# A change to a kernel

A Trainium2 kernel in Tile for eight cores. Each change is traced through the code before it is run; then its result is given, and at the end why.

## The inputs

From the reference program:

~~~python
D_MODEL = 1024
BATCH = 1
SEQ = 512
DEPTH = 2
N_MIXERS = 2
RMS_EPS = 1e-6
NEG_INF = -1e30
A_HEADS = 16
A_KV_HEADS = 4
A_HEAD_DIM = D_MODEL // A_HEADS
A_WINDOW = 128
A_BLOCK = 128
A_IN = (A_HEADS + 2 * A_KV_HEADS) * A_HEAD_DIM
B_HEADS = 8
B_HEAD_DIM = D_MODEL // B_HEADS
B_CONV = 4
B_CHUNK = 64
B_IN = 4 * D_MODEL + 4 * B_HEADS
N_GROUPS = 4
EXPERTS_PER_GROUP = 8
N_EXPERTS = N_GROUPS * EXPERTS_PER_GROUP
TOP_K = 2
D_EXPERT = D_MODEL // 4
kernel_name = "hybrid_swa_gdn_hmoe_encoder"
_drawn_inputs = setup_float32
def setup_float32(seed: int = 0) -> dict:
    key = jax.random.key(0)
    ks = jax.random.split(key, 24)
    n_a = (DEPTH + 1) // 2
    n_b = DEPTH // 2
    f32 = jnp.float32
    def nrm(k, shape, fan_in):
        return jax.random.normal(k, shape, f32) * fan_in ** -0.5
    def gain(k, shape):
        return 1.0 + 0.02 * jax.random.normal(k, shape, f32)
    dt = jnp.exp(jax.random.uniform(ks[12], (n_b, 2, B_HEADS), f32, math.log(1e-3), math.log(1e-1)))
    return {
        "x": jax.random.normal(ks[0], (BATCH, SEQ, D_MODEL), f32),
        "norm_mix": gain(ks[1], (DEPTH, D_MODEL)),
        "norm_ffn": gain(ks[2], (DEPTH, D_MODEL)),
        "attn_w_in": nrm(ks[3], (n_a, D_MODEL, A_IN), D_MODEL),
        "attn_q_gain": gain(ks[4], (n_a, A_HEAD_DIM)),
        "attn_k_gain": gain(ks[5], (n_a, A_HEAD_DIM)),
        "attn_sink": 0.5 * jax.random.normal(ks[6], (n_a, A_HEADS), f32),
        "attn_w_out": nrm(ks[7], (n_a, A_HEADS * A_HEAD_DIM, D_MODEL), A_HEADS * A_HEAD_DIM),
        "gdn_w_in": nrm(ks[8], (n_b, D_MODEL, B_IN), D_MODEL),
        "gdn_conv": nrm(ks[9], (n_b, B_CONV, 3 * D_MODEL), B_CONV),
        "gdn_a_log": jnp.log(jax.random.uniform(ks[10], (n_b, 2, B_HEADS), f32, 1.0, 16.0)),
        "gdn_dt_bias": dt + jnp.log(-jnp.expm1(-dt)),
        "gdn_o_gain": gain(ks[11], (n_b, B_HEAD_DIM)),
        "gdn_w_out": nrm(ks[13], (n_b, D_MODEL, D_MODEL), D_MODEL),
        "moe_w_group": nrm(ks[14], (DEPTH, D_MODEL, N_GROUPS), D_MODEL),
        "moe_b_group": 0.01 * jax.random.normal(ks[15], (DEPTH, N_GROUPS), f32),
        "moe_w_expert": nrm(ks[16], (DEPTH, D_MODEL, N_EXPERTS), D_MODEL),
        "moe_b_expert": 0.01 * jax.random.normal(ks[17], (DEPTH, N_EXPERTS), f32),
        "moe_w_gate": nrm(ks[18], (DEPTH, N_EXPERTS, D_MODEL, D_EXPERT), D_MODEL),
        "moe_w_up": nrm(ks[19], (DEPTH, N_EXPERTS, D_MODEL, D_EXPERT), D_MODEL),
        "moe_w_down": nrm(ks[20], (DEPTH, N_EXPERTS, D_EXPERT, D_MODEL), D_EXPERT),
    }
def setup_float32(seed=0):
    import zlib
    import numpy as np
    out = dict(_drawn_inputs(seed))
    spreads = {}
    factors = {'attn_k_gain': 2.669, 'gdn_o_gain': 2.962, 'moe_b_group': 2.872, 'attn_sink': 3.303}
    for name, (base, spread) in spreads.items():
        noise = np.random.default_rng([zlib.crc32(name.encode()), seed]).standard_normal(out[name].shape)
        drawn = base * np.exp(spread * noise) if base else spread * noise
        out[name] = __import__('jax').numpy.asarray(drawn.astype(out[name].dtype))
    for name, factor in factors.items():
        out[name] = (out[name] * factor).astype(out[name].dtype)
    return out
def setup_inputs():
    return {k: jnp.asarray(v).astype(jnp.bfloat16) for k, v in setup_float32(0).items()}
~~~

## The kernel

This version passes the check below. Parts that the changes do not touch are left out, as marked.

~~~python
import numpy as np
import concourse.bass as bass
import concourse.tile as tile
from concourse import mybir
F32 = mybir.dt.float32
BF16 = mybir.dt.bfloat16
U32 = mybir.dt.uint32
ACT = mybir.ActivationFunctionType
OP = mybir.AluOpType
AX = mybir.AxisListType
GROUPS = [list(range(8))]
ALL8 = ("core_a", "core_b", "hbm")
DBG = None
I32 = mybir.dt.int32
BRANCH = (mybir.EngineType.PE, mybir.EngineType.Activation, mybir.EngineType.DVE, mybir.EngineType.Pool,
          mybir.EngineType.SP)
D = 1024
EPS = 1e-6
CAPS = (64, 80)
LEVELS = (1, 2, 4, 8, 16, 32)
def input_shard_spec():
    return {
        "moe_w_gate": (None, ALL8, None, None),
        "moe_w_up": (None, ALL8, None, None),
        "moe_w_down": (None, ALL8, None, None),
        "gdn_a_log": (None, None, ALL8),
        "gdn_dt_bias": (None, None, ALL8),
    }
def _tables():
# ... lines 30 to 44 left out
        same = (rr // (2 * n)) == (cc // (2 * n))
# ... lines 46 to 57 left out
    t["iota1"] = np.tile(np.arange(1, 97, dtype=np.float32), (128, 1)).astype(bf)
# ... lines 59 to 62 left out
    t["iota32"] = np.tile(np.arange(32, dtype=np.float32), (128, 1))
# ... lines 64 to 67 left out
    tri2 = np.concatenate([tr, tr], 2).reshape(64, 256)
    t["bfA"] = np.concatenate([t["identb"], np.concatenate([tri2, tri2], 0).astype(bf), t["mincl"].reshape(128, 256), ms.reshape(128, 256).astype(bf), t["iota1"]], 1)
    t["fpA"] = np.concatenate([t["dist"], t["fold"], t["identf"], t["iota32"], t["halfm"], hx], 1).astype(np.float32)
    return t
def kernel(tc, ins, outs):
# ... lines 73 to 77 left out
    with ExitStack() as ctx:
        cp = ctx.enter_context(tc.tile_pool(name="cst", bufs=1))
        wk = ctx.enter_context(tc.tile_pool(name="wk", bufs=1))
        ps = ctx.enter_context(tc.tile_pool(name="ps", bufs=8, space=bass.MemoryType.PSUM))
        apx = ExitStack()
        ap = apx.enter_context(tc.tile_pool(name="att", bufs=1))
        cur = [wk]
        def sb(shape, dt, name, pool=None, **kw):
            return (pool or cur[0]).tile(list(shape), dt, name=name, **kw)
        def pst(shape, dt, name):
            return ps.tile(list(shape), dt, name=name, tag="bank")
        def dbg(name, t):
            if DBG is not None:
                DBG(nc, name, t)
        nc.scalar.preload_act_table_set("natural_log_exp_and_others")
        wz = cp.tile([128, 256], BF16, name="wz")
        nc.vector.memset(wz[:], 0.0)
        def warm(n, src=None):
            pw = pst([128, 256], F32, "warm")
            if src is not None:
                in_order(nc.tensor.matmul(pw[0:src.shape[-1], :], lhsT=src, rhs=wz[:], start=True, stop=True))
            for _ in range(n):
                in_order(nc.tensor.matmul(pw[:], lhsT=wz[:, 0:128], rhs=wz[:], start=True, stop=True))
        order = {}
        def in_order(inst):
            if order:
                if order["last"] is not None:
                    then(order["last"], inst)
                order["last"] = inst
            return inst
        def mmul(o, l, r, first, last):
            return in_order(nc.tensor.matmul(o, lhsT=l, rhs=r, start=first, stop=last))
        xin = ins["x"].rearrange("b s d -> (b s) d")
        XW = sb([128, 4, D], BF16, "XW", ap)
# ... lines 112 to 116 left out
        def const(name, dt, eng):
            a = tabs[name]
            h = nc.inline_tensor(a, name="tab_" + name)
            tl = cp.tile(list(a.shape), dt, name="c_" + name)
            eng.dma_start(out=tl[:], in_=h[:])
            return tl
# ... lines 123 to 127 left out
        iota1 = bfA[:, 896:992]
# ... lines 129 to 131 left out
        for i, nm in enumerate(("attn_q_gain", "attn_k_gain")):
# ... lines 133 to 137 left out
        WA = sb([128, 8, 256], BF16, "WA", ap)
# ... lines 139 to 151 left out
        slope = cp.tile([128, 2], F32, name="slope")
# ... lines 153 to 157 left out
        for dh in range(2):
            nc.sync.dma_start(out=XOb[dh * 64:(dh + 1) * 64, :], in_=xin[bass.ds(pid * 64, 64), dh * 512:(dh + 1) * 512])
        WOUT = sb([128, 8, D], BF16, "WOUT", wk, tag="WO")
        wout = ins["attn_w_out"][0].rearrange("(c p) n -> p c n", p=128)
        for hf in range(2):
# ... lines 163 to 174 left out
        gates = []
        def gate(dst, src):
            gates.append(nc.gpsimd.tensor_copy(dst, src.to_broadcast(list(dst.shape))))
        NOS = mybir.DependencyInfo(mybir.DependencyClass.NoSync, mybir.DependencyReason.DATA)
        def table(name, after, *before):
            pl = nc.scalar.preload_act_table_set(name)
            tc.add_manual_dep(pl.ins, after.ins.name, NOS, reason="act table order")
            return pl
        def after_table(inst, pl):
            tc.add_manual_dep(inst.ins, pl.ins.name, NOS, reason="act table order")
            return inst
        def then(prev, inst):
            tc.add_manual_dep(inst.ins, prev.ins.name, NOS, reason="issue order")
            return inst
        def after_ple(inst, ple):
            return after_table(inst, ple[0]) if ple else inst
        WG, WU, WD = [], [], []
        for l in range(2):
            WG.append(sb([128, 8, 4, 256], BF16, f"WG{l}"))
            WU.append(sb([128, 8, 4, 256], BF16, f"WU{l}"))
        def load_gu(l, es, src=None):
            for W, nm in ((WG, "moe_w_gate"), (WU, "moe_w_up")):
                if src is not None:
                    gate(W[l][0:1, 0, es[0]:es[-1] + 1, 0:1], src)
            for e in es:
                for W, nm in ((WG, "moe_w_gate"), (WU, "moe_w_up")):
                    nc.sync.dma_start(out=W[l][:, :, e, :], in_=ins[nm][l, e].rearrange("(c p) f -> p c f", p=128))
        def load_d(l, es, src=None):
            if len(WD) <= l:
                WD.append(sb([128, 2, 4, D], BF16, f"WD{l}", wk, tag="WD"))
            if src is not None:
                gate(WD[l][0:1, 0, es[0]:es[-1] + 1, 0:1], src)
            for e in es:
                nc.sync.dma_start(out=WD[l][:, :, e, :], in_=ins["moe_w_down"][l, e].rearrange("(c p) f -> p c f", p=128))
        load_gu(0, (0, 1, 2))
        GW = sb([128, 8, 4, 128], BF16, "GW", wk, tag="GW")
        GAB = sb([128, 8, 32], BF16, "GAB")
        gwin = ins["gdn_w_in"][0].rearrange("(c p) n -> p c n", p=128)
        dtb = sb([128, 2, 2], BF16, "dtb")
        lvlt = cp.tile([128, 832], BF16, name="c_lvl")
# ... lines 215 to 218 left out
        nc.sync.dma_start(out=dtb[:, 1, :], in_=ins["gdn_a_log"].rearrange("o d h -> (o d h)").partition_broadcast(128))
        def load_gdn(src):
            gate(GW[0:1, 0, :, 0:1], src)
            gate(GAB[0:1, 0:1, 0:1], src)
            for part in range(4):
                nc.sync.dma_start(out=GW[:, :, part, :], in_=gwin[:, :, bass.ds(pid * 128 + part * 1024, 128)])
            nc.sync.dma_start(out=GAB[:], in_=gwin[:, :, 4096:4128])
            gate(lvlt[0:1, 0:1], src[:, 0, :])
            nc.sync.dma_start(out=lvlt[:], in_=lvl_h[:])
        eps = cp.tile([128, 2], F32, name="eps")
        nc.vector.memset(eps[:, 0:1], EPS)
        nc.vector.memset(eps[:, 1:2], -0.5 * float(np.log(128.0)))
        onesf = cp.tile([128, 128], F32, name="onesf")
        nc.vector.memset(onesf[:], 1.0)
        mhalf = cp.tile([128, 1], F32, name="mhalf")
        nc.vector.memset(mhalf[:], -0.5)
        cola = cp.tile([128, 16], F32, name="cola")
        cols = cp.tile([128, 20], F32, name="cols")
        gmix = [cola[:, 0:8], cola[:, 8:16]]
        gffn = [cols[:, 0:8], cols[:, 8:16]]
        gqk = cp.tile([128, 1], F32, name="gqk")
        def prep_cola():
            pr_ = pst([128, 16], BF16, "prow")
            nc.tensor.transpose(pr_[:], rowa[:], identb[0:16, 0:16])
            nc.vector.tensor_copy(cola[:], pr_[:])
        def prep_cols():
            pr_ = pst([128, 20], BF16, "prow")
            nc.tensor.transpose(pr_[:], rows[:], identb[0:20, 0:20])
            nc.vector.tensor_copy(cols[:], pr_[:])
            nc.vector.scalar_tensor_tensor(out=gqk[:], in0=cols[:, 16:17], scalar=-0.125, in1=cols[:, 17:18], op0=OP.mult, op1=OP.mult)
        WRc = sb([128, 2, 8, 80], BF16, "WRc")
        RB = sb([128, 2, 40], F32, "RB")
        def prep_router():
            WRf = sb([128, 8, 40], F32, "WRf", ap)
            nc.gpsimd.memset(WRf[:], 0.0)
            nc.gpsimd.memset(RB[:], -1e30)
            for l in range(2):
                for c0, c1, o in ((0, 4, 0), (4, 36, 8)):
                    nc.gpsimd.tensor_tensor(out=WRf[:, :, o:o + c1 - c0], in0=WRb[:, l, :, c0:c1],
                                            in1=gffn[l].unsqueeze(2).to_broadcast([128, 8, c1 - c0]), op=OP.mult)
                    nc.gpsimd.tensor_copy(RB[:, l, o:o + c1 - c0], RBb[:, l, c0:c1])
                nc.gpsimd.tensor_copy(WRc[:, l, :, 0:40], WRf[:])
                nc.gpsimd.tensor_tensor(out=WRc[:, l, :, 40:80], in0=WRf[:], in1=WRc[:, l, :, 0:40], op=OP.subtract)
        DG = sb([128, 4, 3, 128], BF16, "DG", wk)
        ccol = cp.tile([128, 12], F32, name="ccol")
        def prep_ccol():
            pcr = pst([128, 12], BF16, "pcr")
            nc.tensor.transpose(pcr[:], crow[:], identb[0:12, 0:12])
            nc.vector.tensor_copy(ccol[:], pcr[:])
        def prep_conv():
            for tap in range(4):
                for part in range(3):
                    i = tap * 3 + part
                    dg = nc.gpsimd.tensor_scalar(out=DG[:, tap, part, :], in0=identb, scalar1=ccol[:, i:i + 1], scalar2=None, op0=OP.mult)
                    tc.add_manual_dep(dg.ins, gates[-1].ins.name, NOS, reason="loads first")
        def square_half(X, ss, hf, nm):
            junk = sb([128, 256], BF16, nm + "_sq", tag="sqjunk", bufs=2)
            return nc.scalar.activation(out=junk[:], in_=X[:, hf * 256:(hf + 1) * 256], func=ACT.Square, accum_out=ss[:, hf:hf + 1])
        def folded_rstd(X, nm):
            ss = sb([128, 2], F32, nm + "_ss")
            for hf in range(2):
                square_half(X, ss, hf, nm)
            return rstd_of(ss, nm)
        def rstd_of(ss, nm):
            p = pst([128, 1], F32, nm + "_pss")
            for hf in range(2):
                mmul(p[:], fold, ss[:, hf:hf + 1], hf == 0, hf == 1)
            v = sb([128, 1], F32, nm + "_v")
            nc.vector.tensor_scalar(out=v[:], in0=p[:], scalar1=EPS, scalar2=None, op0=OP.add)
            r = sb([128, 1], F32, nm + "_r")
            nc.gpsimd.tensor_tensor(out=r[:], in0=v[:], in1=mhalf[:], op=OP.pow)
            return r
        def out_proj(A, W, Xin, name, **kw):
            Xo = sb([128, 512], F32, name, wk, **(kw or dict(tag="Xres", bufs=2)))
            for hf in range(2):
                q = slice(hf * 256, (hf + 1) * 256)
                px = pst([128, 256], F32, "px")
                for p in range(8):
                    for h in range(2):
                        mmul(px[h * 64:(h + 1) * 64, :], A[:, p, :], W[:, p, h * 512 + hf * 256:h * 512 + hf * 256 + 256], p == 0, p == 7)
                nc.vector.tensor_tensor(out=Xo[:, q], in0=Xin[:, q], in1=px[:], op=OP.add)
            return Xo
        def gview(g):
            return g.rearrange("p (dh c) -> p c dh", dh=2).unsqueeze(3).to_broadcast([128, 4, 2, 64])
        def lnexp_rsqrt(dst, src, scale):
            nc.scalar.activation(out=dst, in_=src, func=ACT.Ln, scale=scale, bias=eps[0:dst.shape[0], 0:1])
            nc.scalar.activation(out=dst, in_=dst, func=ACT.Exp, scale=-0.5)
        cur[0] = ap
        WAg = sb([128, 8, 256], BF16, "WAg")
        XT = sb([128, 8, 512], BF16, "XT")
# ... lines 309 to 311 left out
        QT = sb([128, 512], BF16, "QTa")
        KT = sb([128, 512], BF16, "KTa")
        V = sb([128, 4, 64], BF16, "V")
# ... lines 315 to 317 left out
        def x_in(t):
            jk = sb([128, D], BF16, "jw", tag="jw", bufs=2)
            nc.scalar.activation(out=jk[:], in_=XW[:, t, :], func=ACT.Square, accum_out=ssx[:, t:t + 1])
            pw = pst([128, 8, 128], BF16, "pt_w")
            for c in range(8):
                nc.tensor.transpose(pw[:, c, :], XW[:, t, c * 128:(c + 1) * 128], identb)
            for hf in range(2):
                nc.vector.tensor_copy(XT[:, hf * 4:hf * 4 + 4, t * 128:(t + 1) * 128], pw[:, hf * 4:hf * 4 + 4, :])
        def x_proj(t):
            if t % 2 == 0:
                pqkv[t // 2] = pst([128, 2, 256], F32, "pqkv")
            for c in range(8):
                mmul(pqkv[t // 2][:, t % 2, :], XT[:, c, t * 128:(t + 1) * 128], WAg[:, c, :], c == 0, c == 7)
        def x_norm(i):
# ... lines 332 to 344 left out
            QK = sb([128, 2, 2, 2, 64], BF16, "QK", tag="QK", bufs=2)
# ... lines 346 to 381 left out
        OSA = sb([128, 8, 64], BF16, "OSA")
# ... lines 383 to 387 left out
        def rng(b):
            k0, k1 = max(b - 1, 0), min(b + 2, 4)
            return k0, k1, (k1 - k0) * 128, (k0 - b + 1) * 128
        def att_a(b):
            k0, k1, w, o = rng(b)
            S = sb([128, 2, 384], F32, "S", tag="S", bufs=4)
# ... lines 394 to 405 left out
        def att_b(b):
            k0, k1, w, o = rng(b)
            nc.vector.tensor_tensor(out=den[:, b, :], in0=den[:, b, :], in1=sd[:, b, :], op=OP.add)
            nc.vector.reciprocal(out=rden[:, b, :], in_=den[:, b, :])
            ppts[b] = [pst([128, 3, 128], BF16, "ppt") for _ in range(2)]
            for h in range(2):
                PN = sb([128, 384], BF16, "PN", tag="PN", bufs=4)
                nc.vector.tensor_scalar(out=PN[:, 0:w], in0=PBs[b][:, h, 0:w], scalar1=rden[:, b, h:h + 1], scalar2=None, op0=OP.mult)
                for j in range(k1 - k0):
                    nc.tensor.transpose(ppts[b][h][:, j, :], PN[:, j * 128:(j + 1) * 128], identb)
        def att_c(b):
            k0, k1, w, o = rng(b)
            n = k1 - k0
            PTs = sb([128, 2, 3, 128], BF16, "PTs", tag="PTs", bufs=2)
            nc.vector.tensor_copy(PTs[:, 0, 0:n, :], ppts[b][0][:, 0:n, :])
            nc.scalar.copy(out=PTs[:, 1, 0:n, :], in_=ppts[b][1][:, 0:n, :])
            po = pst([128, 128], F32, "po")
            for h in range(2):
                for j in range(n):
                    mmul(po[h * 64:(h + 1) * 64, :], V[:, k0 + j, :], PTs[:, h, j, :], j == 0, j == n - 1)
            nc.scalar.copy(out=OSA[:, 2 * b:2 * b + 2, :].rearrange("p a b -> p (a b)"), in_=po[:])
# ... lines 427 to 439 left out
        XO = sb([128, 512], F32, "XO0", wk, tag="XO0")
        nc.gpsimd.tensor_copy(XO[:], XOb[:])
        prep_router()
        ORA = sb([128, 8, 64], BF16, "ORA", wk)
# ... lines 444 to 453 left out
        def moe(l, X, nm, dense=False):
            with tc.tile_pool(name="moe" + nm, bufs=1, reuse_waits="tile") as mp:
                cur[0] = mp
                XN = moe_body(l, X, nm, dense)
            cur[0] = wk
            return XN
        def moe_body(l, X, nm, dense):
            hall = [sb([128, 8, 256], BF16, nm + f"hall{i}", tag=f"hall{i}") for i in range(2)]
            call = sb([128, 8, 32], BF16, nm + "call", tag="call")
            cmb = sb([128, 32], BF16, nm + "cmb", tag="cmb")
            HX, LX, sqs = [], [], []
            ss = sb([128, 2], F32, nm + "_ss")
            for hf in range(2):
                ptf = pst([128, 2, 128], F32, nm + "ptf")
                for ci in range(2):
                    c = 2 * hf + ci
                    nc.tensor.transpose(ptf[:, ci, :], X[:, c * 128:(c + 1) * 128], identf)
                sqs.append(square_half(X, ss, hf, nm))
                HX.append(sb([128, 2, 128], BF16, nm + f"HX{hf}", tag=f"HX{hf}"))
                LX.append(sb([128, 2, 128], BF16, nm + f"LX{hf}", tag=f"LX{hf}"))
                nc.scalar.copy(out=HX[hf][:], in_=ptf[:])
                nc.vector.tensor_tensor(out=LX[hf][:], in0=ptf[:], in1=HX[hf][:], op=OP.subtract)
            r = rstd_of(ss, nm)
            plg = pst([128, 40], F32, nm + "plg")
            for src, w in ((HX, 0), (HX, 40), (LX, 0)):
                for c in (0, 1, 4, 5, 2, 3, 6, 7):
                    dh = c // 4
                    for h in range(2):
                        mmul(plg[h * 64:(h + 1) * 64, :], src[c % 4 // 2][:, c % 2, dh * 64:(dh + 1) * 64], WRc[:, l, c, w:w + 40],
                             src is HX and w == 0 and c == 0, src is LX and c == 7)
            warm(20)
            lge = sb([128, 40], F32, nm + "lge", tag="lge")
            nc.vector.scalar_tensor_tensor(out=lge[:], in0=plg[:], scalar=r[:, 0:1], in1=RB[:, l, :], op0=OP.mult, op1=OP.add)
            HN = [sb([128, 256], BF16, nm + f"HN{i}", tag=f"HN{i}", bufs=2) for i in range(2)]
            for i in range(2):
                nc.scalar.activation(out=HN[i][:], in_=X[:, i * 256:(i + 1) * 256], func=ACT.Copy, scale=r[:, 0:1])
            lg = lge[:, 0:8]
            le = lge[:, 8:40].rearrange("p (g e) -> p g e", g=4)
# ... lines 492 to 495 left out
            pen = sb([128, 4], F32, nm + "pen", tag="pen")
            nc.vector.tensor_tensor(out=pen[:], in0=iota32[:, 0:4], in1=i8[:, 0:1].to_broadcast([128, 4]), op=OP.not_equal)
            lm = sb([128, 4, 8], F32, nm + "lm", tag="lm")
            nc.vector.scalar_tensor_tensor(out=lm[:], in0=pen[:].unsqueeze(2).to_broadcast([128, 4, 8]), scalar=-1e30, in1=le,
                                           op0=OP.mult, op1=OP.add)
            w8 = sb([128, 8], F32, nm + "w8", tag="w8")
            j8 = sb([128, 8], U32, nm + "j8", tag="j8")
            lmf = lm[:].rearrange("p a b -> p (a b)")
            nc.vector.max(out=w8[:], in_=lmf)
            dw = sb([128, 1], F32, nm + "dw", tag="dw")
            nc.vector.tensor_tensor(out=dw[:], in0=w8[:, 1:2], in1=w8[:, 0:1], op=OP.subtract)
            nc.vector.max_index(out=j8[:], in_max=w8[:], in_values=lmf)
            ngm = sb([128, 1], F32, nm + "ngm", tag="ngm")
# ... lines 509 to 536 left out
            cw = sb([128, 8, 4], BF16, nm + "cw", tag="cw")
            nc.vector.tensor_copy(cw[:], call[:, :, bass.ds(pid_v * 4, 4)])
            YS = [sb([128, 8, 256], BF16, nm + f"YS{i}", tag=f"YS{i}") for i in range(2)]
            YR = [sb([128, 8, 256], BF16, nm + f"YR{i}", tag=f"YR{i}") for i in range(2)]
# ... lines 541 to 546 left out
            GA = [sb([128, 8, 256], BF16, nm + f"GA{i}", wk, tag=f"GA{i}") for i in range(2)]
            RBC = sb([128, 8, 65], F32, nm + "RBC", wk, tag="RBC")
            nx = [GA[0], GA[1]] + ([RBC] if l == 0 else [])
            with tc.collective(replica_groups=GROUPS, shared_outs=[t[:] for t in YR + nx], sems=2 + len(nx)) as cc:
# ... lines 551 to 553 left out
                XF = []
                if l == 0:
                    XN = sb([128, 512], F32, nm + "XN", wk, tag="Xres", bufs=2)
# ... lines 557 to 579 left out
                if l == 0:
# ... lines 581 to 589 left out
                    RS = sb([128, 65], F32, nm + "RS", wk, tag="RS")
                    nc.scalar.activation(out=RS[:], in_=vb[:], func=ACT.Exp, scale=-0.5)
                    inc.append(cc.remote_dma_broadcast_einops(RBC[:], RS[:], remote_sem=cc.sems[4], repeat="R p t -> S p R t"))
                    pre = gdn_first(GA[0])
                for i in range(1, len(nx)):
                    cc.wait_inc(cc.sems[2 + i], inc[i], acquire=[nx[i][:]])
            return (XN, GA, RBC, pre, pln) if l == 0 else GA, last
        def slots(l, nm, hall, call, cw, YS, ple):
            sel = sb([128, 8, 4], BF16, nm + "sel", tag="sel")
            nc.vector.tensor_scalar(out=sel[:], in0=cw[:], scalar1=0.0, scalar2=None, op0=OP.is_gt)
            ppos = pst([128, 8, 4], F32, nm + "ppos")
            mmul(ppos[:], tri2[0:64, 0, :], sel[0:64], True, False)
            for R in range(7):
                mmul(ppos[:, R + 1:8, :], tri2[0:64, 1, :], sel[0:64, R:R + 1, :].to_broadcast([64, 7 - R, 4]), False, R == 6)
            ext = CAPS[l] > 64
            W_ = CAPS[l]
            posm = sb([128, 8, 4], BF16, nm + "posm", tag="posm")
            nc.vector.scalar_tensor_tensor(out=posm[:], in0=ppos[:], scalar=1.0, in1=sel[:], op0=OP.add, op1=OP.mult)
            XG = sb([128, 8, 4, W_], BF16, nm + "XG", tag=f"XG{l}")
            PM = sb([128, 8, 4, 64], BF16, nm + "PM", tag="PM")
            for R in range(8):
                nc.vector.tensor_tensor(
                    out=PM[:, R], in0=iota1[:, 0:64].unsqueeze(1).to_broadcast([128, 4, 64]),
                    in1=posm[:, R, :].unsqueeze(2).to_broadcast([128, 4, 64]), op=OP.is_equal)
            if ext:
                PMx = sb([128, 32, 32], BF16, nm + "PMx", tag="PMx")
                nc.vector.tensor_tensor(out=PMx[:], in0=iota1[:, 64:96].unsqueeze(1).to_broadcast([128, 32, 32]),
                                        in1=posm[:].rearrange("p r e -> p (r e)").unsqueeze(2).to_broadcast([128, 32, 32]), op=OP.is_equal)
                pmx = lambda ip, R: PMx[ip, R * 4:R * 4 + 4, :].rearrange("p a b -> p (a b)")
            pg = [[pst([128, 2, 256], F32, nm + "pg") for _ in range(2)] for _ in range(2)]
            for R in range(8):
                for c in range(4):
                    for dh in range(2):
                        mmul(pg[c // 2][dh][:, c % 2, :], hall[c // 2][dh * 64:(dh + 1) * 64, R, c % 2 * 128:(c % 2 + 1) * 128],
                             PM[dh * 64:(dh + 1) * 64, R].rearrange("p a b -> p (a b)"), R == 0 and c % 2 == 0, R == 7 and c % 2 == 1)
            for cp2 in range(2):
                for ci in range(2):
                    for dh in range(2):
                        c = dh * 4 + cp2 * 2 + ci
                        i_ = pg[cp2][dh][:, ci, :].rearrange("p (e f) -> p e f", e=4)
                        if dh == 0:
                            nc.vector.tensor_scalar(out=XG[:, c, :, 0:64], in0=i_, scalar1=gffn[l][:, c:c + 1], scalar2=None, op0=OP.mult)
                        else:
                            nc.scalar.activation(out=XG[:, c, :, 0:64], in_=i_, func=ACT.Copy, scale=gffn[l][:, c:c + 1])
            if ext:
                nx_ = W_ - 64
                pgx = [pst([128, 4, 4, nx_], F32, nm + "pgx") for _ in range(2)]
                for c in range(4):
                    for R in range(8):
                        for dh in range(2):
                            ip = slice(dh * 64, dh * 64 + 64)
                            mmul(pgx[dh][:, c], hall[c // 2][ip, R, c % 2 * 128:(c % 2 + 1) * 128], PMx[ip, R * 4:R * 4 + 4, 0:nx_], R == 0, R == 7)
                for c in range(4):
                    i_ = [pgx[dh][:, c] for dh in range(2)]
                    nc.vector.tensor_scalar(out=XG[:, c, :, 64:W_], in0=i_[0], scalar1=gffn[l][:, c:c + 1], scalar2=None, op0=OP.mult)
                    nc.scalar.activation(out=XG[:, 4 + c, :, 64:W_], in_=i_[1], func=ACT.Copy, scale=gffn[l][:, 4 + c:5 + c])
            pcs = pst([128, 3, 4], F32, nm + "pcs")
            for pa in range(2):
                for R in range(8):
                    mmul(pcs[:, pa, 0:2], PM[0:64, R, 2 * pa:2 * pa + 2, :].rearrange("p a b -> p (a b)"),
                         cw[0:64, R, 2 * pa:2 * pa + 2], R == 0, R == 7)
            cs4 = sb([128, 2, 2], F32, nm + "cs4", tag="cs4")
            nc.vector.tensor_tensor(out=cs4[:], in0=pcs[:, 0:2, 0:2], in1=halfm.rearrange("p (a b) -> p a b", a=2), op=OP.mult)
            cs = sb([128, 3], F32, nm + "cs", tag="cs")
            nc.vector.tensor_reduce(out=cs[:, 0:2], in_=cs4[:], axis=AX.X, op=OP.add)
            if ext:
                for R in range(8):
                    mmul(pcs[:, 2, :], pmx(slice(0, 64), R), cw[0:64, R, :], R == 0, R == 7)
                cx4 = sb([128, 4], F32, nm + "cx4", tag="cx4")
                nc.vector.tensor_tensor(out=cx4[:], in0=pcs[:, 2, :], in1=halfx, op=OP.mult)
                nc.vector.tensor_reduce(out=cs[:, 2:3], in_=cx4[:], axis=AX.X, op=OP.add)
            NP = 3 if ext else 2
            PT = sb([128, NP, 8, 64], BF16, nm + "PT", tag=f"PT{l}")
            for pa in range(NP):
                ppt = pst([128, 8, 64], BF16, nm + "pptm")
                for R in range(8):
                    src = PM[0:64, R, 2 * pa:2 * pa + 2, :].rearrange("p a b -> p (a b)") if pa < 2 else pmx(slice(0, 64), R)
                    nc.tensor.transpose(ppt[:, R, :], src, identb[0:64, 0:64])
                nc.scalar.copy(out=PT[:, pa], in_=ppt[:])
            HD = sb([128, 2, 2, 2, 96 if ext else 64], BF16, nm + "HD", tag=f"HD{l}")
            if ext:
                nc.gpsimd.memset(HD[:, :, :, :, W_:96], 0.0)
            for pa in range(2):
                pgt = pst([128, 2, 2, W_], F32, nm + "pgt")
# ... lines 674 to 692 left out
            YE = sb([128, NP, 2, 2, 256], BF16, nm + "YE", tag=f"YE{l}")
# ... lines 694 to 736 left out
            return last
        def every(l, nm, hall, cw, YS, ple):
            cwh = sb([128, 8, 4], F32, nm + "fcw", tag="fcw")
            nc.vector.tensor_scalar(out=cwh[:], in0=cw[:], scalar1=0.5, scalar2=None, op0=OP.mult)
# ... lines 741 to 770 left out
        CH = ((0, 1, 4, 5), (2, 3, 6, 7))
        def gav(g, c):
            return g[:].rearrange("p r (c t) -> p r c t", c=4)[:, :, c // 4 * 2 + c % 2, :]
        def proj_half(pq, part, hf, g):
            return [mmul(pq[:], GW[:, c, part, :], gav(g, c), c == 0, c == 7) for c in CH[hf]]
        def gates_half(pab, hf, g):
            for R in range(8):
                for c in CH[hf]:
                    mmul(pab[(R % 2) * 64:(R % 2) * 64 + 64, R // 2, :], gav(g, c)[:, R, :], GAB[:, c, :], c == 0 and R < 2, c == 7 and R >= 6)
        def gdn_first(g):
            pk_ = pst([128, 8, 64], F32, "pproj")
            proj_half(pk_, 1, 0, g)
            pab = pst([128, 4, 32], F32, "pab")
            gates_half(pab, 0, g)
            return pk_, pab
        late = []
        def load_late(src):
            WO2 = sb([128, 8, D], BF16, "WO2", wk, tag="WO")
            late.append(WO2)
            wo2 = ins["gdn_w_out"][0].rearrange("(c p) n -> p c n", p=128)
            gate(WO2[0:1, 0:8:4, 0:1], src)
            for hf in range(2):
                nc.sync.dma_start(out=WO2[:, hf * 4:hf * 4 + 4, :], in_=wo2[:, hf * 4:hf * 4 + 4, :])
            load_gu(1, (0, 1, 2, 3), src)
            load_d(1, range(4), src)
        def gdn(X2, lastm, slow=False):
            gpx = ExitStack()
            cur[0] = gpx.enter_context(tc.tile_pool(name="gdn", bufs=1, reuse_waits="tile"))
# ... lines 799 to 803 left out
            UP = sb([128, 3, 516], BF16, "UP")
# ... lines 805 to 810 left out
            half = cp.tile([128, 1], F32, name="half")
# ... lines 812 to 816 left out
            pp = {1: pk_}
            def proj(part, hf, cs=range(4)):
                if hf == 0 and cs[0] == 0:
                    pp[part] = pst([128, 8, 64], F32, "pproj")
                for i in cs:
                    c = CH[hf][i]
                    mmul(pp[part][:], GW[:, c, part, :], gav(GA[hf], c), c == 0, c == 7)
# ... lines 824 to 826 left out
            QKV = sb([128, 3, 512], BF16, "QKV")
            pc = {}
            def conv(part, taps=range(4)):
                if taps[0] == 0:
                    pc[part] = pst([128, 512], F32, "pconv")
                for tap in taps:
                    mmul(pc[part][:], DG[:, tap, part, :], UP[:, part, tap:tap + 512], tap == 0, tap == 3)
            def silu(part):
                th = sb([128, 512], F32, "thg", tag="th", bufs=2)
                ti = nc.scalar.activation(out=th[:], in_=pc[part][:], func=ACT.Tanh, scale=0.5)
                qi = nc.vector.scalar_tensor_tensor(out=QKV[:, part, :], in0=th[:], scalar=1.0, in1=pc[part][:], op0=OP.add, op1=OP.mult)
                return ti, qi
            def f_up(part):
                return nc.vector.tensor_tensor(out=UP[:, part, 2:514].rearrange("p (a b) -> p a b", a=8), in0=pp[part][:], in1=rbc, op=OP.mult)
# ... lines 841 to 857 left out
            tc.add_manual_dep(li.ins, ei.ins.name, NOS, reason="act table order")
            ple2 = table("exp_and_others", li)
            nc.vector.scalar_tensor_tensor(out=lnv[:], in0=av[:], scalar=0.0, in1=lnv[:], op0=OP.max, op1=OP.add)
            G = sb([128, 4, 2], F32, "G")
# ... lines 862 to 871 left out
            RHS = sb([128, 2, 2, 4, 128], BF16, "RHS")
            def f_rhs(d, after=None):
                for hl, g_ in enumerate((G, Gl)):
                    for t in range(4):
                        eng_ = nc.gpsimd if d == 1 and (hl == 1 or t > 1) else nc.vector
                        ri = eng_.tensor_scalar(out=RHS[:, hl, d, t, :], in0=mincl[:, d, :], scalar1=g_[:, t, d:d + 1], scalar2=None, op0=OP.mult)
                        if after is not None and eng_ is nc.vector:
                            tc.add_manual_dep(ri.ins, after.ins.name, NOS, reason="keys first")
# ... lines 880 to 889 left out
            QT = QKV[:, 0, :]
            sq = sb([128, 2, 512], BF16, "sqg")
            nc.scalar.activation(out=sq[:, 1, :], in_=KTg, func=ACT.Square)
            ET = sb([128, 2, 4, 128], BF16, "ET")
            ETm = sb([128, 2, 4, 128], BF16, "ETm")
            ER = sb([128, 2, 4, 128], BF16, "ER")
# ... lines 896 to 899 left out
            def pdf_mm(d):
                return [mmul(pdf[d][:], mstr[:, d, :], RHS[:, hl, d], hl == 0, hl == 1) for hl in range(2)]
            def per_mm(d):
                return [mmul(per[d][:, t, :], g_[:, t, d:d + 1].to_broadcast([128, 128]), mincl[:, d, :], hl == 0, hl == 1)
                        for t in range(4) for hl, g_ in enumerate((Gb, Glb))]
# ... lines 905 to 927 left out
            KM = sb([128, 4, 128], BF16, "KM")
            VM = sb([128, 4, 128], BF16, "VM")
            KE = sb([128, 2, 4, 128], BF16, "KE")
            KC = sb([128, 2, 4, 128], BF16, "KC")
            AT = sb([128, 2, 4, 128], BF16, "AT")
            e3 = sb([128, 3, 2, 4], F32, "e3")
            def f_e3():
                pe3 = pst([128, 3, 2, 4], F32, "pe3")
                for i in range(3):
                    for d in range(2):
                        mk = (mincl[:, d, :], mstr[:, d, :], onesb[:])[i]
                        for hl, g_ in enumerate((Gb, Glb)):
                            mmul(pe3[:, i, d, :], mk, g_[:, :, d], hl == 0, hl == 1)
                nc.scalar.activation(out=e3[:], in_=pe3[:], func=ACT.Exp)
            def f_km():
                p4 = pst([128, 4, 128], BF16, "p4")
                for t in range(4):
                    in_order(nc.tensor.transpose(p4[:, t, :], KTg[:, t * 128:(t + 1) * 128], identb))
                nc.scalar.copy(out=KM[:], in_=p4[:])
                for d in range(2):
                    nc.gpsimd.tensor_tensor(out=KE[:, d], in0=KM[:], in1=e3[:, 0, d, :].unsqueeze(2).to_broadcast([128, 4, 128]), op=OP.mult)
                for d in range(2):
                    nc.gpsimd.tensor_tensor(out=KC[:, d], in0=KM[:], in1=e3[:, 1, d, :].unsqueeze(2).to_broadcast([128, 4, 128]), op=OP.mult)
            LT = [sb([128, 4, 128], BF16, f"LT{d}") for d in range(2)]
            T = [None, None]
            TT = [None, None]
            def bmm(o, l, r, first=True, last=True):
                res = []
                for t in range(4):
                    for i in range(2):
                        ip = slice(i * 64, i * 64 + 64)
                        res.append(mmul(o[ip, t, :], l(ip, t), r(ip, t), first, last))
                return res
            def pk(x):
                return lambda ip, t: x[ip, t, :]
            idb = lambda ip, t: identb[ip, ip]
            def f_lt(d):
                for t in range(4):
                    lt = nc.vector.scalar_tensor_tensor(out=LT[d][:, t, :], in0=pgm[:, t, :], scalar=bs[:, t, d:d + 1], in1=ET[:, d, t, :],
                                                        op0=OP.mult, op1=OP.mult)
                    if d:
                        then(tadd[0], lt)
            tadd = []
            def f_t0(d):
                TT[d] = sb([128, 4, 64], BF16, f"TT{d}", tag=f"TT{d}", bufs=2)
                for i in range(2):
                    ip = slice(i * 64, i * 64 + 64)
                    nc.vector.tensor_tensor(out=TT[d][ip], in0=LT[d][ip, :, ip], in1=lvl[ip, 0, d:d + 1, :].to_broadcast([64, 4, 64]), op=OP.mult)
                tadd.append(nc.vector.tensor_tensor(out=TT[d][:], in0=TT[d][:], in1=idp.unsqueeze(1).to_broadcast([128, 4, 64]), op=OP.add))
                pI = pst([128, 4, 64], F32, "pI")
                bmm(pI, pk(TT[d]), idb)
                T[d] = sb([128, 4, 64], BF16, f"T{d}", tag=f"T{d}", bufs=2)
                nc.scalar.copy(out=T[d][:], in_=pI[:])
            def f_y(a, d):
                pY = pst([128, 4, 64], F32, "pY")
                bmm(pY, lambda ip, t: LT[d][ip, t, ip], pk(T[d]))
                Y[d] = sb([128, 4, 64], BF16, f"Y{d}", tag=f"Y{d}", bufs=2)
                return nc.vector.tensor_tensor(out=Y[d][:], in0=pY[:], in1=lvl[:, a, 1 - d:2 - d, :].to_broadcast([128, 4, 64]), op=OP.mult)
            Y = [None, None]
# ... lines 987 to 997 left out
            def f_vm():
                p4 = pst([128, 4, 128], BF16, "p4")
                for t in range(4):
                    in_order(nc.tensor.transpose(p4[:, t, :], QKV[:, 2, t * 128:(t + 1) * 128], identb))
                nc.vector.tensor_tensor(out=VM[:], in0=p4[:], in1=nk[:].unsqueeze(2).to_broadcast([128, 4, 128]), op=OP.mult)
            def f_ssq():
                nc.scalar.activation(out=sq[:, 0, :], in_=QT, func=ACT.Square)
                for t in range(4):
                    mmul(pss[:, 0, t:t + 1], sq[:, 0, t * 128:(t + 1) * 128], onesb[:, 0:1], True, True)
                nc.vector.tensor_scalar(out=v2[:, 0, :], in0=pss[:, 0, :], scalar1=0.25 * 512 * EPS, scalar2=512 * EPS * EPS, op0=OP.mult, op1=OP.add)
            def f_at():
                pqk = pst([128, 4, 128], F32, "pqk")
                for t in range(4):
                    mmul(pqk[:, t, :], KTg[:, t * 128:(t + 1) * 128], QT[:, t * 128:(t + 1) * 128], True, True)
                QKs = sb([128, 4, 128], BF16, "QKs")
                nc.scalar.copy(out=QKs[:], in_=pqk[:])
                for d in range(2):
                    nc.gpsimd.tensor_tensor(out=AT[:, d], in0=QKs[:], in1=ETm[:, d], op=OP.mult)
            ZG = sb([128, 512], F32, "ZG")
            def f_z():
                th = sb([128, 512], F32, "thz", tag="th", bufs=2)
                zs = sb([128, 512], F32, "zs")
                nc.vector.tensor_tensor(out=zs[:].rearrange("p (a b) -> p a b", a=8), in0=pp[3][:], in1=rbc, op=OP.mult)
                nc.scalar.activation(out=th[:], in_=zs[:], func=ACT.Tanh, scale=0.5)
                nc.vector.scalar_tensor_tensor(out=ZG[:], in0=th[:], scalar=1.0, in1=zs[:], op0=OP.add, op1=OP.mult)
            QE = sb([128, 2, 4, 128], BF16, "QE")
            def f_qe():
                for d in range(2):
                    nc.gpsimd.tensor_tensor(out=QE[:, d], in0=QT.rearrange("p (t q) -> p t q", t=4), in1=ER[:, d], op=OP.mult)
            def f_er():
                for d in range(2):
                    nc.scalar.activation(out=ER[:, d], in_=per[d][:], func=ACT.Exp)
            f_er()
            fillers = [lambda: warm(2), lambda: conv(0, (0, 1)), lambda: (conv(0, (2, 3)), silu(0)), lambda: (f_at(), f_vm(), f_qe()), f_ssq]
            def fill():
                if fillers:
                    fillers.pop(0)()
# ... lines 1035 to 1086 left out
            NW = sb([128, 2, 4, 128], BF16, "NW")
            def f_nw():
                for d in range(2):
                    pw_ = pst([128, 4, 128], F32, "pw_")
                    for t in range(4):
                        mmul(pw_[:, t, :], KE[:, d, t, :], TTf[d][:, t, :], True, True)
                    if d == 1:
                        nc.scalar.mul(out=NW[:, d], in_=pw_[:], mul=-1.0)
                    else:
                        nc.vector.tensor_scalar(out=NW[:, d], in0=pw_[:], scalar1=-1.0, scalar2=None, op0=OP.mult)
            VN = sb([128, 2, 4, 128], BF16, "VN")
            ST = sb([128, 2, 4, 128], BF16, "ST")
# ... lines 1099 to 1105 left out
            OG = sb([128, 4, 128], BF16, "OG")
            OS = sb([128, 8, 64], BF16, "OS")
            def omul(t, l, r):
                g = bank[t]
                seen[g] += 1
                mmul(pO[t], l, r, seen[g] == 1, seen[g] == total[g])
            def scan(step):
                tt = (step, 3 - step)
                pvs = []
                for d in range(2):
                    t = tt[d]
                    pv = pst([128, 128], F32, "pv")
                    mmul(pv[:], TTf[d][:, t, :], VM[:, t, :], True, step == 0)
                    pvs.append(pv)
                for d in range(2):
                    if step:
                        mmul(pvs[d][:], NW[:, d, tt[d], :], ST[:, d, step - 1, :], False, True)
                for d in range(2):
                    nc.scalar.activation(out=VN[:, d, tt[d], :], in_=pvs[d][:], func=ACT.Copy, scale=bs[:, tt[d], d:d + 1])
                if step == 0:
                    f_nw()
                elif step > 1:
                    warm(2)
                if step < 3:
                    for d in range(2):
                        t = tt[d]
                        pS = pst([128, 128], F32, "pS")
                        mmul(pS[:], KC[:, d, t, :], VN[:, d, t, :], True, True)
                        if step == 0:
                            nc.vector.tensor_copy(ST[:, d, 0, :], pS[:])
                        else:
                            nc.vector.scalar_tensor_tensor(out=ST[:, d, step, :], in0=ST[:, d, step - 1, :], scalar=e3[:, 2, d, t:t + 1],
                                                           in1=pS[:], op0=OP.mult, op1=OP.add)
                for d in range(2):
                    if step:
                        omul(tt[d], QE[:, d, tt[d], :], ST[:, d, step - 1, :])
                for d in range(2):
                    omul(tt[d], AT[:, d, tt[d], :], VN[:, d, tt[d], :])
                if step < 2:
                    proj(3, 1, (2 * step, 2 * step + 1))
                if step == 1:
                    f_z()
            def tail_a(g):
                b = (0, 3) == g
                for i, t in enumerate(g):
                    ossq = sb([128, 128], F32, "ossq", tag="ossq", bufs=2)
                    si = nc.scalar.activation(out=ossq[:], in_=pO[t], func=ACT.Square, accum_out=oss[:, int(b), i:i + 1])
                v2g = v2[:, 0, 1:3] if not b else v2[:, 0, 0:4:3]
                rs = rso[:, int(b), :]
                ri = nc.vector.scalar_tensor_tensor(out=rs, in0=oss[:, int(b), :], scalar=1.0 / 128, in1=v2g, op0=OP.mult, op1=OP.add)
                nc.gpsimd.tensor_tensor(out=rs, in0=rs, in1=mhalf[:].to_broadcast([128, 2]), op=OP.pow)
                return ri, si
            def tail_b(g, prev):
                rs = rso[:, int((0, 3) == g), :]
                for i, t in enumerate(g):
                    if i == 0:
                        then(prev[0], nc.vector.tensor_scalar(out=OG[:, t, :], in0=pO[t], scalar1=rs[:, i:i + 1], scalar2=None, op0=OP.mult))
                    else:
                        then(prev[1], nc.scalar.activation(out=OG[:, t, :], in_=pO[t], func=ACT.Copy, scale=rs[:, i:i + 1]))
                    pot = pst([128, 128], BF16, "pot")
                    in_order(nc.tensor.transpose(pot[:], OG[:, t, :], identb))
                    then(prev[0], nc.vector.scalar_tensor_tensor(out=OS[:, 2 * t:2 * t + 2, :].rearrange("p a b -> p (a b)"), in0=pot[:], scalar=og5[:, 0:1],
                                                              in1=ZG[:, t * 128:(t + 1) * 128], op0=OP.mult, op1=OP.mult))
            for step in range(4):
                scan(step)
            tail_a((1, 2))
            ri = tail_a((0, 3))
            warm(3, VN[:, 0, 3, :])
            tail_b((1, 2), ri)
            warm(5, OG[:, 2, :])
            tail_b((0, 3), ri)
            warm(5, OG[:, 3, :])
            dbg("OS", OS)
            OR = sb([128, 8, 64], BF16, "OR")
            order.clear()
            with tc.collective(replica_groups=GROUPS, shared_outs=[OR[:]], sems=1) as cc:
# ... lines 1182 to 1188 left out
        def finish(FA, eng):
            ov = out.rearrange("b (r t) d -> t (b r) d", r=8)
            for hf in range(2):
                for dh in range(2):
                    eng.dma_start(out=ov[:, :, dh * 512 + hf * 256:dh * 512 + hf * 256 + 256],
                                  in_=FA[hf][dh * 64:(dh + 1) * 64, :, :])
        X2, lastm = moe(0, X1, "m0")
        X3 = gdn(X2, lastm)
        X4, lastm = moe(1, X3, "m1")
# ... lines 1198 to 1202 left out
            def reload_d(l):
                WD[l] = sb([128, 2, 4, D], BF16, f"WDs{l}", wk, tag="WD")
                for e in range(4):
                    nc.scalar.dma_start(out=WD[l][:, :, e, :], in_=ins["moe_w_down"][l, e].rearrange("(c p) f -> p c f", p=128))
# ... lines 1207 to 1213 left out
~~~

## The check

Each version is built for the chip and then run in the instruction-level simulator with its race detector on. The run must end, and the outputs must be finite and agree with the reference within bounds. A version can fail by a data race, a semaphore race, a deadlock, NaN or inf, wrong values, a read of memory that it has not written, or a refusal by the build. The simulator fills memory that was never written with NaN and refuses most reads of bytes that still belong to an earlier tile. Tile gives a tile its slot at its first write; tiles of one tag take their slots in the order in which the code first writes them, while other ready work may be reordered; a deadlock over slots is found when the kernel is built.

## Change 1, to the kernel above

~~~diff
--- before.py
+++ after.py
@@ -92,12 +92,14 @@
         nc.scalar.preload_act_table_set("natural_log_exp_and_others")
         wz = cp.tile([128, 256], BF16, name="wz")
         nc.vector.memset(wz[:], 0.0)
-        def warm(n, src=None):
+        def warm(n, src=None, after=None):
             pw = pst([128, 256], F32, "warm")
             if src is not None:
                 in_order(nc.tensor.matmul(pw[0:src.shape[-1], :], lhsT=src, rhs=wz[:], start=True, stop=True))
             for _ in range(n):
-                in_order(nc.tensor.matmul(pw[:], lhsT=wz[:, 0:128], rhs=wz[:], start=True, stop=True))
+                wi = in_order(nc.tensor.matmul(pw[:], lhsT=wz[:, 0:128], rhs=wz[:], start=True, stop=True))
+                if after is not None:
+                    after = None if then(after, wi) else None
         order = {}
         def in_order(inst):
             if order:
@@ -279,12 +281,14 @@
             for hf in range(2):
                 square_half(X, ss, hf, nm)
             return rstd_of(ss, nm)
-        def rstd_of(ss, nm):
+        def rstd_of(ss, nm, prev=None):
             p = pst([128, 1], F32, nm + "_pss")
             for hf in range(2):
                 mmul(p[:], fold, ss[:, hf:hf + 1], hf == 0, hf == 1)
             v = sb([128, 1], F32, nm + "_v")
-            nc.vector.tensor_scalar(out=v[:], in0=p[:], scalar1=EPS, scalar2=None, op0=OP.add)
+            vi = nc.vector.tensor_scalar(out=v[:], in0=p[:], scalar1=EPS, scalar2=None, op0=OP.add)
+            if prev is not None:
+                then(prev, vi)
             r = sb([128, 1], F32, nm + "_r")
             nc.gpsimd.tensor_tensor(out=r[:], in0=v[:], in1=mhalf[:], op=OP.pow)
             return r
@@ -472,16 +476,16 @@
                 HX.append(sb([128, 2, 128], BF16, nm + f"HX{hf}", tag=f"HX{hf}"))
                 LX.append(sb([128, 2, 128], BF16, nm + f"LX{hf}", tag=f"LX{hf}"))
                 nc.scalar.copy(out=HX[hf][:], in_=ptf[:])
-                nc.vector.tensor_tensor(out=LX[hf][:], in0=ptf[:], in1=HX[hf][:], op=OP.subtract)
-            r = rstd_of(ss, nm)
+                lx = nc.vector.tensor_tensor(out=LX[hf][:], in0=ptf[:], in1=HX[hf][:], op=OP.subtract)
+            r = rstd_of(ss, nm, lx)
             plg = pst([128, 40], F32, nm + "plg")
             for src, w in ((HX, 0), (HX, 40), (LX, 0)):
                 for c in (0, 1, 4, 5, 2, 3, 6, 7):
                     dh = c // 4
                     for h in range(2):
-                        mmul(plg[h * 64:(h + 1) * 64, :], src[c % 4 // 2][:, c % 2, dh * 64:(dh + 1) * 64], WRc[:, l, c, w:w + 40],
+                        lgl = mmul(plg[h * 64:(h + 1) * 64, :], src[c % 4 // 2][:, c % 2, dh * 64:(dh + 1) * 64], WRc[:, l, c, w:w + 40],
                              src is HX and w == 0 and c == 0, src is LX and c == 7)
-            warm(20)
+            warm(20, after=lgl)
             lge = sb([128, 40], F32, nm + "lge", tag="lge")
             nc.vector.scalar_tensor_tensor(out=lge[:], in0=plg[:], scalar=r[:, 0:1], in1=RB[:, l, :], op0=OP.mult, op1=OP.add)
             HN = [sb([128, 256], BF16, nm + f"HN{i}", tag=f"HN{i}", bufs=2) for i in range(2)]
@@ -613,36 +617,44 @@
                     in1=posm[:, R, :].unsqueeze(2).to_broadcast([128, 4, 64]), op=OP.is_equal)
             if ext:
                 PMx = sb([128, 32, 32], BF16, nm + "PMx", tag="PMx")
-                nc.vector.tensor_tensor(out=PMx[:], in0=iota1[:, 64:96].unsqueeze(1).to_broadcast([128, 32, 32]),
-                                        in1=posm[:].rearrange("p r e -> p (r e)").unsqueeze(2).to_broadcast([128, 32, 32]), op=OP.is_equal)
+                nc.gpsimd.memset(PMx[:, :, W_ - 64:32], 0.0)
+                nc.vector.tensor_tensor(out=PMx[:, :, 0:W_ - 64], in0=iota1[:, 64:W_].unsqueeze(1).to_broadcast([128, 32, W_ - 64]),
+                                        in1=posm[:].rearrange("p r e -> p (r e)").unsqueeze(2).to_broadcast([128, 32, W_ - 64]), op=OP.is_equal)
                 pmx = lambda ip, R: PMx[ip, R * 4:R * 4 + 4, :].rearrange("p a b -> p (a b)")
             pg = [[pst([128, 2, 256], F32, nm + "pg") for _ in range(2)] for _ in range(2)]
-            for R in range(8):
-                for c in range(4):
-                    for dh in range(2):
-                        mmul(pg[c // 2][dh][:, c % 2, :], hall[c // 2][dh * 64:(dh + 1) * 64, R, c % 2 * 128:(c % 2 + 1) * 128],
-                             PM[dh * 64:(dh + 1) * 64, R].rearrange("p a b -> p (a b)"), R == 0 and c % 2 == 0, R == 7 and c % 2 == 1)
-            for cp2 in range(2):
+            nx_ = W_ - 64
+            def gather(cs, Rs):
+                for R in Rs:
+                    for c in cs:
+                        for dh in range(2):
+                            mmul(pg[c // 2][dh][:, c % 2, :], hall[c // 2][dh * 64:(dh + 1) * 64, R, c % 2 * 128:(c % 2 + 1) * 128],
+                                 PM[dh * 64:(dh + 1) * 64, R].rearrange("p a b -> p (a b)"), R == 0 and c % 2 == 0, R == 7 and c % 2 == 1)
+            def evacuate(cp2):
                 for ci in range(2):
                     for dh in range(2):
                         c = dh * 4 + cp2 * 2 + ci
                         i_ = pg[cp2][dh][:, ci, :].rearrange("p (e f) -> p e f", e=4)
-                        if dh == 0:
+                        if dh == 0 and not (ext and cp2 == 1 and ci == 1):
                             nc.vector.tensor_scalar(out=XG[:, c, :, 0:64], in0=i_, scalar1=gffn[l][:, c:c + 1], scalar2=None, op0=OP.mult)
                         else:
                             nc.scalar.activation(out=XG[:, c, :, 0:64], in_=i_, func=ACT.Copy, scale=gffn[l][:, c:c + 1])
-            if ext:
-                nx_ = W_ - 64
-                pgx = [pst([128, 4, 4, nx_], F32, nm + "pgx") for _ in range(2)]
-                for c in range(4):
+            def gather_ext(cp2):
+                pgx = pst([128, 2, 2, 4, nx_], F32, nm + "pgx")
+                for ci in range(2):
                     for R in range(8):
                         for dh in range(2):
                             ip = slice(dh * 64, dh * 64 + 64)
-                            mmul(pgx[dh][:, c], hall[c // 2][ip, R, c % 2 * 128:(c % 2 + 1) * 128], PMx[ip, R * 4:R * 4 + 4, 0:nx_], R == 0, R == 7)
-                for c in range(4):
-                    i_ = [pgx[dh][:, c] for dh in range(2)]
-                    nc.vector.tensor_scalar(out=XG[:, c, :, 64:W_], in0=i_[0], scalar1=gffn[l][:, c:c + 1], scalar2=None, op0=OP.mult)
-                    nc.scalar.activation(out=XG[:, 4 + c, :, 64:W_], in_=i_[1], func=ACT.Copy, scale=gffn[l][:, 4 + c:5 + c])
+                            mmul(pgx[:, dh, ci], hall[cp2][ip, R, ci * 128:(ci + 1) * 128], PMx[ip, R * 4:R * 4 + 4, 0:nx_], R == 0, R == 7)
+                for dh in range(2):
+                    c = dh * 4 + cp2 * 2
+                    nc.vector.tensor_tensor(out=XG[:, c:c + 2, :, 64:W_], in0=pgx[:, dh],
+                                            in1=gffn[l][:, c:c + 2].unsqueeze(2).unsqueeze(3).to_broadcast([128, 2, 4, nx_]), op=OP.mult)
+            gather(range(4), range(4))
+            for cp2 in range(2):
+                gather((2 * cp2, 2 * cp2 + 1), range(4, 8))
+                evacuate(cp2)
+                if ext:
+                    gather_ext(cp2)
             pcs = pst([128, 3, 4], F32, nm + "pcs")
             for pa in range(2):
                 for R in range(8):
@@ -1170,9 +1182,8 @@
                 scan(step)
             tail_a((1, 2))
             ri = tail_a((0, 3))
-            warm(3, VN[:, 0, 3, :])
+            warm(8, VN[:, 0, 3, :])
             tail_b((1, 2), ri)
-            warm(5, OG[:, 2, :])
             tail_b((0, 3), ri)
             warm(5, OG[:, 3, :])
             dbg("OS", OS)
~~~

### Trace

1. Hunks in order.
   - `warm` gains `after`: a NoSync edge onto its first filler matmul.
   - `rstd_of` gains `prev`: an edge onto the add that writes `v`.
   - `moe_body` names `lx` and `lgl` and passes both on.
   - `slots`, `PMx`: the compare narrows to `W_ - 64` columns and a GpSimd memset fills the rest.
   - `slots`, main gather: split into `gather` and `evacuate`; one evacuation moves from VectorE to ScalarE.
   - `slots`, extension gather: `pgx` was two tiles indexed by `dh`, allocated once. It becomes one tile `[128, 2, 2, 4, nx_]` per `cp2`, evacuated by one `tensor_tensor` per `dh`.
   - Tail of `gdn`: `warm(3, ...)` becomes `warm(8, ...)`, and `warm(5, OG[:, 2, :])` goes.

2. `warm` and `rstd_of`. Could the new edges close a cycle? `then(after, wi)` makes `wi` follow `lgl`, the last logits matmul. Both are TensorE work, and `wi` reads only `wz`. In `rstd_of`, `vi` follows `lx`. `lx` needs `ptf` and the ScalarE copy into `HX[1]`; neither needs `v` or `r`. No loop exists. `then` is defined before any call passes `after`, and after the first trip `after` is None whichever arm the conditional takes.

3. `PMx` bytes. With `CAPS = (64, 80)` only `l = 1` has `ext`, so `W_ = 80` and the split is at column 16. `nc.gpsimd.memset(PMx[:, :, 16:32], 0.0)` and the compare on `0:16` together cover all 32 columns. `iota1[:, 64:80]` holds 65 to 80. The later `pmx(...)` transposes read all 128 columns of an R, every one written. Both writers touch SBUF, legal for GpSimd and VectorE, and the columns are disjoint.

4. Main gather and its flags. `gather(range(4), range(4))` runs R = 0..3 over c = 0..3. Bank `pg[0][0]` is started at R = 0, c = 0. Then c = 1 writes other columns with start False, onto bits just cleared, so it overwrites. R = 1..3 add. `gather((0, 1), range(4, 8))` continues R = 4..7 and stops at R = 7, c = 1. `pg[1]` does likewise with c = 2, 3. Each of the four banks is written by one `dh` only, because the index is `pg[c // 2][dh]`. Every partial sum is kept.

5. `evacuate`: at `cp2 = 1`, `ci = 1`, `dh = 0`, c is 3 and ScalarE takes it with a `[128, 1]` scale, as it does for the upper half. c still visits 0..7 once across the two calls, so `XG[:, c, :, 0:64]` is complete.

6. Slots of tag `bank`. First writes run: four `pg`, `pgx` for `cp2 = 0`, `pgx` for `cp2 = 1`, `pcs`: seven of eight slots. The old code also had 4 + 2 + 1. The first `pgx` needs 2·2·4·16·4 = 1024 bytes, inside a 2 KiB bank. No shortage arises.

7. Shapes of the new evacuation: `pgx[:, dh]` is `[128, 2, 4, 16]`; `gffn[1][:, c:c + 2]` with c = 0, 4, 2, 6 broadcasts to the same shape; `XG[:, c:c + 2, :, 64:80]` matches. One input is in PSUM and one in SBUF, which VectorE may take.

8. Does `pgx` accumulate correctly with both `dh` groups in one bank? The loop nests `ci`, then R, then `dh`. For `ci = 0`: R = 0, `dh = 0` starts and writes region (0, 0). R = 0, `dh = 1` starts too. The Trainium skill's PSUM page says a start clears the bits of the whole 2 KiB bank on the quadrants written, here all four. So R = 1, `dh = 0` finds its bits clear and overwrites: the R = 0 term of every `dh = 0` region is lost. `dh = 1` keeps its terms.

9. Does that loss change numbers? R = 0 brings at most 64 tokens. `posm` is `(ppos + 1) * sel`, and for R = 0 only the `tri2[0:64, 0, :]` matmul counts. The table is in `_tables`, left out. If it is a strict prefix, as the `+ 1` and `iota1` starting at 1 suggest, `posm` is at most 64 there. The compare is against 65..80, so `PMx` is zero for R = 0 and the lost term is zero. The flag error then does no harm to values. The start at `ci = 1` clears bits of finished regions only; their data stay.

10. Can the two `dh` streams write this bank at the same time? `ip = slice(dh * 64, dh * 64 + 64)` puts the operands of `dh = 0` on partitions 0–63 and those of `dh = 1` on 64–127, so the matmuls sit on different row tiles of the array. Both outputs, `pgx[:, 0, ci]` and `pgx[:, 1, ci]`, cover all 128 partitions of the one bank. They are issued back to back: (R 0, dh 0), (R 0, dh 1), (R 1, dh 0), and so on to (R 7, dh 1), 32 matmuls per `pgx`.

11. What orders them? They write disjoint columns on one queue. The tensor engine page has matmuls of distinct row groups run concurrently, a few nanoseconds apart; completing in program order does not prevent overlapping writes. The PSUM page says different row tiles may not access one bank at once and that software must synchronise them; measured, a width of 4 or more fp32 columns raises the collision. Each matmul here streams 4·16 = 64 columns. Two TensorE instructions get queue order only from Tile, which is not enough across row tiles. `in_order` adds at most a NoSync edge, no wait.

12. Does other printed code share a bank across row tiles? `bmm` uses both halves, but its outputs `o[ip, t, :]` lie in different quadrants. `pg` separates by `dh`, and the removed `pgx[dh]` did too. `ppos`, `pcs` and the `PT` transposes read partitions 0–63 only. The new `pgx` is the lone overlap.

13. Tail of `gdn`: `warm(8, VN[:, 0, 3, :])` writes and discards its own bank; dropping the `OG[:, 2, :]` warm removes one reader and no needed wait.

14. Weighing. Deadlock, space and unwritten reads close. In the values, the cleared bits lose only a term that is most likely zero. The unsynchronised writes of two row tiles into one bank × quadrant repeat all through the layer-1 extension gather. They are met in `slots` before any value is compared, so a PSUM bank conflict is the forecast. The main doubt is whether that conflict is flagged, since the sums themselves may come out right.

Verdict before the run: it fails with a data race (chance of passing: 27 in 100).

### Result

The version failed with a data race.

~~~text
concourse.bass_interp.WorkerRaceCondition: Worker process crashed during simulation: 1 (exit code 1), 2 (exit code 1), 3 (exit code 1), 4 (exit code 1), 5 (exit code 1), 6 (exit code 1), 7 (exit code 1), 8 (exit code 1)
Worker 1 raised bass_rust.PsumBankConflict: PSUM bank conflict (core 0): PE WRITE(m1pgx_2555) and the earlier PE WRITE(m1pgx_2555) both use PSUM bank 4, partitions 0-31, and nothing orders them: the earlier instruction is PE instruction #2848 and engine PE is only synchronized with PE instructions through #2750. PSUM collision: two Tensor Engine matmuls from different row tiles (stationary operands at SBUF partitions 0 and 64, tiling mode 64x128) write the same PSUM bank quadrant (partitions 0-127 and 0-127) without ordering. The PE array runs different row tiles of one tiling mode concurrentl [cut]
Prior Instruction I-2556 :  PE Matmult wait:S[DVE_88]>=239 out=[dt.float32@m1pgx_2555_set:[[256, 128], [1, 64]]] in=[dt.bfloat16@m1PMx_2496_set:[[1024, 64], [32, 4], [1, 16]], dt.bfloat16@m1hall0_2314_set:[[2048, 64], [1, 128]]] start_tensor_calc=True stop_tensor_calc=False tile_size=(64, 128) tile_position=(0, 0) ldweights=False  layer=timed_kernel
Current Instruction I-2557 :  PE Matmult out=[dt.float32@m1pgx_2555_set+128:[[256, 128], [1, 64]]] in=[dt.bfloat16@m1PMx_2496_set+65536:[[1024, 64], [32, 4], [1, 16]], dt.bfloat16@m1hall0_2314_set+131072:[[2048, 64], [1, 128]]] start_tensor_calc=True stop_tensor_calc=False tile_size=(64, 128) tile_position=(64, 0) ldweights=False  layer=timed_kernel
Prior Instruction Traceback:
File "kernel.py", line 1208, in kernel
X4, lastm = moe(1, X3, "m1")
File "kernel.py", line 461, in moe
XN = moe_body(l, X, nm, dense)
File "kernel.py", line 548, in moe_body
last = slots(l, nm, hall, call, cw, YS, ple)
~~~

## Trying a fix

Steps 10 and 11 found this: I-2556 (row tile 0) and I-2557 (row tile 64, offset 128, `dh = 1`) write `m1pgx_2555` in bank 4, unordered; the message is cut. Each `dh` needs its own bank; allocating both once keeps step 6's seven slots and also ends step 8's clearing.

~~~diff
--- before.py
+++ after.py
@@ -639,14 +639,14 @@
                         else:
                             nc.scalar.activation(out=XG[:, c, :, 0:64], in_=i_, func=ACT.Copy, scale=gffn[l][:, c:c + 1])
+            pgx = [pst([128, 4, 4, nx_], F32, nm + "pgx") for _ in range(2)] if ext else None
             def gather_ext(cp2):
-                pgx = pst([128, 2, 2, 4, nx_], F32, nm + "pgx")
                 for ci in range(2):
                     for R in range(8):
                         for dh in range(2):
                             ip = slice(dh * 64, dh * 64 + 64)
-                            mmul(pgx[:, dh, ci], hall[cp2][ip, R, ci * 128:(ci + 1) * 128], PMx[ip, R * 4:R * 4 + 4, 0:nx_], R == 0, R == 7)
+                            mmul(pgx[dh][:, 2 * cp2 + ci], hall[cp2][ip, R, ci * 128:(ci + 1) * 128], PMx[ip, R * 4:R * 4 + 4, 0:nx_], R == 0, R == 7)
                 for dh in range(2):
                     c = dh * 4 + cp2 * 2
-                    nc.vector.tensor_tensor(out=XG[:, c:c + 2, :, 64:W_], in0=pgx[:, dh],
+                    nc.vector.tensor_tensor(out=XG[:, c:c + 2, :, 64:W_], in0=pgx[dh][:, 2 * cp2:2 * cp2 + 2],
                                             in1=gffn[l][:, c:c + 2].unsqueeze(2).unsqueeze(3).to_broadcast([128, 2, 4, nx_]), op=OP.mult)
             gather(range(4), range(4))
~~~

Each `pgx[dh]` now takes writes from one row tile only, and its eight R terms per column block run without a foreign start between them. Each tile needs 1024 bytes, and the count stays 4 + 2 + 1. The second `gather_ext` writes banks that VectorE reads for `cp2 = 0`, a pair that Tile orders. The remaining risk is a hidden fault in the left-out lines or in the new issue-order edges, which looks small. Chance of passing: 87 in 100.

The patched version passed the check.

The run confirms that with one row tile per bank the conflict is gone; no run was made on a chip. The patch cures the fault. It gives up an overlap: the `cp2 = 1` matmuls now write the banks that VectorE reads for `cp2 = 0`, so Tile makes them wait. The two evacuations per `gather_ext` stay. The new edges, the `PMx` memset and the longer `warm` passed together, none tested alone.

## Why change 1 failed

The deciding rule stands in the message and in the Trainium skill's PSUM page: different row tiles may not access one bank at the same time, and software must order them. Before the change the index of `pgx[dh]` gave each row tile its own bank. A chip would be harmed: the page measured a collision error for this at four or more columns per matmul, and these write 64 (not run here).

The trace in hindsight. The forecast was right. Steps 10 and 11 decided it, and the result settles step 14's doubt whether the conflict is flagged. The last sentence of step 9 does not hold: the `dh = 0` start at `ci = 1` clears bits of finished regions only, but the `dh = 1` start that follows also clears those of the unfinished `pgx[:, 0, 1]`, which is how step 8's loss reaches every `dh = 0` region. Step 9 also rested on the left-out `_tables` and on a guess that the prefix is strict; no run shows whether the lost R = 0 term changes values.

To carry over. When a change merges PSUM tiles, check whether the matmuls writing the merged bank take operands from different row tiles (partitions 0-63 and 64-127 here) onto the same output quadrants; disjoint columns and queue order do not separate them.
